# A change to a kernel

A Trainium2 kernel in Tile. Each change is traced through the code before it is run; then its result is given, and at the end why.

## The inputs

From the reference program:

~~~python
D_MODEL = 2048
BATCH = 1
SEQ = 256
DEPTH = 2
N_A_LAYERS = DEPTH // 2
N_B_LAYERS = DEPTH - N_A_LAYERS
CHUNK = 128
A_WIDTH = D_MODEL
A_GROUPS = 8
A_GROUP_DIM = A_WIDTH // A_GROUPS
HEAD_DIM = 64
N_Q_HEADS = D_MODEL // HEAD_DIM
N_KV_HEADS = 4
Q_PER_KV = N_Q_HEADS // N_KV_HEADS
WINDOW = 128
ROPE_THETA = 10000.0
D_FF = 4 * D_MODEL
LN_EPS = 1e-5
DEEPNORM_ALPHA = (2.0 * DEPTH) ** 0.25
DEEPNORM_BETA = (8.0 * DEPTH) ** -0.25
kernel_name = "yoco_sgu_swa_sink_deepnorm_trunk"
_drawn_inputs = setup_inputs
def setup_inputs(seed: int = 0) -> dict:
    key = jax.random.key(seed)
    ks = jax.random.split(key, 20)
    f32 = jnp.float32
    def nrm(k, shape, scale):
        return jax.random.normal(k, shape, f32) * scale
    x = jax.random.normal(ks[0], (BATCH, SEQ, D_MODEL), f32)
    a_w_in = nrm(ks[1], (N_A_LAYERS, D_MODEL, 2 * A_WIDTH), D_MODEL ** -0.5)
    a_b_in = nrm(ks[2], (N_A_LAYERS, 2 * A_WIDTH), 0.02)
    a_ln_v_g = 1.0 + nrm(ks[3], (N_A_LAYERS, A_WIDTH), 0.02)
    a_ln_v_b = nrm(ks[4], (N_A_LAYERS, A_WIDTH), 0.02)
    a_w_s = nrm(ks[5], (N_A_LAYERS, A_GROUPS, CHUNK, CHUNK), CHUNK ** -0.5)
    a_b_s = 1.0 + nrm(ks[6], (N_A_LAYERS, A_GROUPS, CHUNK), 0.1)
    a_w_out = nrm(ks[7], (N_A_LAYERS, A_WIDTH, D_MODEL), DEEPNORM_BETA * A_WIDTH ** -0.5)
    w_k = nrm(ks[8], (D_MODEL, N_KV_HEADS * HEAD_DIM), D_MODEL ** -0.5)
    w_v = nrm(ks[9], (D_MODEL, N_KV_HEADS * HEAD_DIM), DEEPNORM_BETA * D_MODEL ** -0.5)
    kv_w = jnp.concatenate([w_k, w_v], axis=-1)
    kv_b = nrm(ks[10], (2 * N_KV_HEADS * HEAD_DIM,), 0.02)
    b_w_q = nrm(ks[11], (N_B_LAYERS, D_MODEL, N_Q_HEADS * HEAD_DIM), D_MODEL ** -0.5)
    b_b_q = nrm(ks[12], (N_B_LAYERS, N_Q_HEADS * HEAD_DIM), 0.02)
    b_sinks = nrm(ks[13], (N_B_LAYERS, N_Q_HEADS), 1.0)
    b_w_o = nrm(ks[14], (N_B_LAYERS, N_Q_HEADS * HEAD_DIM, D_MODEL),
                DEEPNORM_BETA * (N_Q_HEADS * HEAD_DIM) ** -0.5)
    mlp_w_up = nrm(ks[15], (DEPTH, D_MODEL, D_FF), DEEPNORM_BETA * D_MODEL ** -0.5)
    mlp_w_down = nrm(ks[16], (DEPTH, D_FF, D_MODEL), DEEPNORM_BETA * D_FF ** -0.5)
    ln_g = 1.0 + nrm(ks[17], (DEPTH, 2, D_MODEL), 0.02)
    ln_b = nrm(ks[18], (DEPTH, 2, D_MODEL), 0.02)
    return {"x": x, "a_w_in": a_w_in, "a_b_in": a_b_in, "a_ln_v_g": a_ln_v_g,
            "a_ln_v_b": a_ln_v_b, "a_w_s": a_w_s, "a_b_s": a_b_s, "a_w_out": a_w_out,
            "kv_w": kv_w, "kv_b": kv_b, "b_w_q": b_w_q, "b_b_q": b_b_q,
            "b_sinks": b_sinks, "b_w_o": b_w_o, "mlp_w_up": mlp_w_up,
            "mlp_w_down": mlp_w_down, "ln_g": ln_g, "ln_b": ln_b}
def setup_inputs(seed=0):
    import zlib
    import numpy as np
    out = dict(_drawn_inputs(seed))
    spreads = {}
    factors = {'a_b_in': 8.0,
     'a_ln_v_g': 31.234,
     'a_ln_v_b': 31.882,
     'kv_b': 7.821,
     'b_b_q': 64.0,
     'b_sinks': 8.0,
     'a_b_s': 3.63,
     'b_w_q': 2.919}
    for name, (base, spread) in spreads.items():
        noise = np.random.default_rng([zlib.crc32(name.encode()), seed]).standard_normal(out[name].shape)
        drawn = base * np.exp(spread * noise) if base else spread * noise
        out[name] = __import__('jax').numpy.asarray(drawn.astype(out[name].dtype))
    for name, factor in factors.items():
        out[name] = (out[name] * factor).astype(out[name].dtype)
    return out
~~~

## The kernel

This version passes the check below.

~~~python
from contextlib import ExitStack
import numpy as np
import concourse.bass as bass
import concourse.tile as tile
from concourse import mybir
from concourse._compat import with_exitstack
from concourse.masks import make_identity
F32 = mybir.dt.float32
F32R = mybir.dt.float32r
AF = mybir.ActivationFunctionType
ALU = mybir.AluOpType
AX = mybir.AxisListType
P = 128
S = 256
NT = S // P
D = 2048
NK = D // P
DFF = 4 * D
NFC = DFF // D
HD = 64
NQH = D // HD
NKV = 4
QPK = NQH // NKV
NG = 8
ALPHA = 4.0 ** 0.25
EPS = 1e-5
NEG = -3.0e38
TILE = 1024
RAW_AHEAD = 3
SPLIT_AHEAD = 3
class Weights:
    def __init__(self, nc, pool, tiles):
        self.nc, self.pool, self.tiles = nc, pool, tiles
        self.raw, self.parts = {}, {}
        self.n_raw = self.n_split = self.n_used = 0
    def ahead(self, n_raw, n_split):
        nc = self.nc
        while self.n_split < min(n_split, len(self.tiles)):
            self._load(self.n_split + 1)
            raw = self.raw.pop(self.n_split)
            hi = self.pool.tile([P, TILE], F32R, tag="w_hi", bufs=SPLIT_AHEAD + 1, name="w_hi")
            lo = self.pool.tile([P, TILE], F32R, tag="w_lo", bufs=SPLIT_AHEAD + 1, name="w_lo")
            nc.scalar.copy(out=hi, in_=raw)
            nc.vector.tensor_tensor(out=lo, in0=raw, in1=hi.bitcast(F32), op=ALU.subtract)
            self.parts[self.n_split] = (hi, lo)
            self.n_split += 1
        self._load(n_raw)
    def _load(self, n):
        while self.n_raw < min(n, len(self.tiles)):
            raw = self.pool.tile([P, TILE], F32, tag="w_raw", bufs=RAW_AHEAD + 1, name="w_raw")
            self.nc.sync.dma_start(out=raw, in_=self.tiles[self.n_raw])
            self.raw[self.n_raw] = raw
            self.n_raw += 1
    def get(self):
        n = self.n_used
        self.n_used += 1
        self.ahead(n + 1 + RAW_AHEAD, n + 1 + SPLIT_AHEAD)
        return self.parts.pop(n)
@with_exitstack
def trunk(ctx: ExitStack, tc: tile.TileContext, t, out):
    nc = tc.nc
    const = ctx.enter_context(tc.tile_pool(name="const", bufs=1))
    wpool = ctx.enter_context(tc.tile_pool(name="wpool", bufs=1))
    big = ctx.enter_context(tc.tile_pool(name="big", bufs=1))
    bc = ctx.enter_context(tc.tile_pool(name="bc", bufs=2))
    work = ctx.enter_context(tc.tile_pool(name="work", bufs=2))
    small = ctx.enter_context(tc.tile_pool(name="small", bufs=2))
    psum = ctx.enter_context(tc.tile_pool(name="psum", bufs=2, space=bass.MemoryType.PSUM))
    def tiles_of(name):
        w = t[name]
        return [w[i] for i in range(w.shape[0])]
    weights = Weights(nc, wpool, [
        x for name in ("win_v", "win_u", "wout", "up0", "down0", "kv", "wq", "wo", "up1", "down1")
        for x in ([] if name.startswith("down") else
                  mlp_order(tiles_of(name), tiles_of("down" + name[2:])) if name.startswith("up") else
                  tiles_of(name))
    ])
    ident = const.tile([P, P], F32, name="ident")
    make_identity(nc, ident)
    half = const.tile([P, 1], F32, name="half")
    nc.gpsimd.memset(half, -0.5)
    def load_const(name, shape, eng=None):
        c = const.tile(shape, F32, name=f"c_{name}")
        (eng or nc.gpsimd).dma_start(out=c, in_=t[name])
        return c
    def load_wide(name):
        c = bc.tile([P, D], F32, tag="wide", name=f"b_{name}")
        nc.gpsimd.dma_start(out=c, in_=t[name].partition_broadcast(P))
        return c
    def split(dst_hi, dst_lo, src):
        nc.scalar.copy(out=dst_hi, in_=src)
        nc.vector.tensor_tensor(out=dst_lo, in0=src, in1=dst_hi.bitcast(F32), op=ALU.subtract)
    def rows_product(stat, fillers=None):
        ps = psum.tile([P, NT, 512], F32, tag="mm", name="ps_r")
        for i in range(NK // 2):
            hi, lo = weights.get()
            for j in range(2):
                k = 2 * i + j
                wh, wl = hi[:, j * 512:(j + 1) * 512], lo[:, j * 512:(j + 1) * 512]
                for tok in range(NT):
                    xh = stat[:, k, tok * P:(tok + 1) * P]
                    xl = stat[:, k, S + tok * P:S + (tok + 1) * P]
                    first, last = k == 0, k == NK - 1
                    nc.tensor.matmul(out=ps[:, tok, :], lhsT=xh, rhs=wh, start=first, stop=False)
                    nc.tensor.matmul(out=ps[:, tok, :], lhsT=xh, rhs=wl, start=False, stop=False)
                    nc.tensor.matmul(out=ps[:, tok, :], lhsT=xl, rhs=wh, start=False, stop=last)
            if fillers is not None:
                fillers(i)
        return ps
    def cols_product(stat, fillers=None):
        ps = psum.tile([P, 2, 2 * S], F32, tag="mm", name="ps_c")
        for i in range(NK // 4):
            hi, lo = weights.get()
            for j in range(4):
                k = 4 * i + j
                for b in range(2):
                    w = slice(j * 256 + b * P, j * 256 + (b + 1) * P)
                    first, last = k == 0, k == NK - 1
                    def high():
                        nc.tensor.matmul(out=ps[:, b, :], lhsT=hi[:, w], rhs=stat[:, k, :],
                                         start=first, stop=last)
                    def low():
                        nc.tensor.matmul(out=ps[:, b, 0:S], lhsT=lo[:, w], rhs=stat[:, k, 0:S],
                                         start=False, stop=False)
                    if last:
                        low()
                        high()
                    else:
                        high()
                        low()
            if fillers is not None:
                fillers(i)
        return ps
    def gather_halves(ps, bias=None):
        part = work.tile([P, 2, S], F32, tag="part", name="part")
        if bias is None:
            nc.scalar.copy(out=part, in_=ps[:, :, S:])
        else:
            for b in range(2):
                nc.scalar.activation(out=part[:, b, :], in_=ps[:, b, S:], func=AF.Identity,
                                     bias=bias[:, b:b + 1])
        full = work.tile([P, 2, S], F32, tag="full", name="full")
        nc.vector.tensor_tensor(out=full, in0=ps[:, :, 0:S], in1=part, op=ALU.add)
        return full
    def stats_tile():
        return small.tile([P, NT, 4, 6], F32, tag="stats", name="stats")
    def moments(stats, tok):
        mv = small.tile([P, 2], F32, tag="mv", bufs=4, name="mv")
        nc.vector.bn_aggr(out=mv, in_=stats[:, tok])
        ve = small.tile([P, 1], F32, tag="ve", bufs=4, name="ve")
        nc.vector.tensor_scalar(out=ve, in0=mv[:, 1:2], scalar1=EPS, scalar2=None, op0=ALU.add)
        rstd = small.tile([P, 1], F32, tag="rstd", bufs=4, name="rstd")
        nc.gpsimd.tensor_tensor(out=rstd, in0=ve, in1=half, op=ALU.pow)
        return mv[:, 0:1], rstd
    def norm_transposed(acc, stats, g, b, xT):
        ms = [moments(stats, tok) for tok in range(NT)]
        for q in range(4):
            pt = psum.tile([P, 4, S], F32, tag="aux", name="pt")
            for tok in range(NT):
                mu, rstd = ms[tok]
                a = acc[:, tok, q * 512:(q + 1) * 512]
                nc.vector.tensor_scalar(out=a, in0=a, scalar1=mu, scalar2=rstd,
                                        op0=ALU.subtract, op1=ALU.mult)
                for k in range(4):
                    nc.tensor.transpose(out=pt[:, k, tok * P:(tok + 1) * P],
                                        in_=a[:, k * P:(k + 1) * P], identity=ident)
            for h in range(2):
                f = work.tile([P, 2, S], F32, tag="full", name="f")
                for k in range(2):
                    kk = 4 * q + 2 * h + k
                    nc.vector.tensor_scalar(out=f[:, k, :], in0=pt[:, 2 * h + k, :],
                                            scalar1=g[:, kk:kk + 1], scalar2=b[:, kk:kk + 1],
                                            op0=ALU.mult, op1=ALU.add)
                kk = slice(4 * q + 2 * h, 4 * q + 2 * h + 2)
                split(xT[:, kk, 0:S], xT[:, kk, S:], f)
    def norm_rows(x, g, b):
        for q in range(4):
            s = slice(q * 512, (q + 1) * 512)
            wide = [P, NT, 512]
            nc.vector.tensor_tensor(out=x[:, :, s], in0=x[:, :, s],
                                    in1=g[:, s].unsqueeze(1).to_broadcast(wide), op=ALU.mult)
            nc.vector.tensor_tensor(out=x[:, :, s], in0=x[:, :, s],
                                    in1=b[:, s].unsqueeze(1).to_broadcast(wide), op=ALU.add)
    def residual(acc, ps, n, stats, scale):
        s = slice(n * 512, (n + 1) * 512)
        for tok in range(NT):
            nc.vector.scalar_tensor_tensor(out=acc[:, tok, s], in0=acc[:, tok, s], scalar=scale,
                                           in1=ps[:, tok, :], op0=ALU.mult, op1=ALU.add)
            if stats is not None:
                nc.vector.bn_stats(out=stats[:, tok, n, :], in_=acc[:, tok, s])
    def mlp(x, xT, g0, b0):
        stats = stats_tile()
        for fc in range(NFC):
            hT = big.tile([P, NK, 2 * S], F32R, tag="hT", name="hT")
            for c in range(NK // 2):
                ps = cols_product(xT)
                full = gather_halves(ps)
                nc.vector.scalar_tensor_tensor(out=full, in0=full, scalar=0.0, in1=full,
                                               op0=ALU.max, op1=ALU.mult)
                split(hT[:, 2 * c:2 * c + 2, 0:S], hT[:, 2 * c:2 * c + 2, S:], full)
                if fc == 0 and c == 1:
                    norm_rows(x, g0, b0)
            for n in range(4):
                ps = rows_product(hT)
                residual(x, ps, n, stats if fc == NFC - 1 else None, ALPHA if fc == 0 else 1.0)
        return stats
    x = big.tile([P, NT, D], F32, tag="xa", name="x")
    xT = big.tile([P, NK, 2 * S], F32R, tag="xT", name="xT")
    ln_c = load_const("ln_c", [P, 6, NK])
    with tc.tile_pool(name="gating", bufs=1) as gp:
        raw = gp.tile([P, NK, S], F32, tag="uT", name="raw")
        for q in range(8):
            s = slice(2 * q, 2 * q + 2)
            (nc.scalar if q % 2 else nc.gpsimd).dma_start(out=raw[:, s, :], in_=t["xT"][:, s, :])
            if q == 0:
                weights.ahead(2, 1)
            split(xT[:, s, 0:S], xT[:, s, S:], raw[:, s, :])
        bv = []
        for n in range(4):
            bv.append(gp.tile([P, 512], F32, tag="bv", bufs=2, name="bv"))
            nc.gpsimd.dma_start(out=bv[n], in_=t["b_in_v"][:, n * 512:(n + 1) * 512].partition_broadcast(P))
        lnv_g = load_wide("lnv_g")
        lnv_b = load_wide("lnv_b")
        bu = gp.tile([P, NK], F32, name="bu")
        nc.gpsimd.dma_start(out=bu, in_=t["b_in_u"])
        bs = gp.tile([P, NG * P], F32, name="bs")
        nc.gpsimd.dma_start(out=bs, in_=t["b_s"].partition_broadcast(P))
        wsT = gp.tile([P, NG, P], F32, name="wsT")
        nc.gpsimd.dma_start(out=wsT, in_=t["w_sT"])
        nc.gpsimd.affine_select(out=wsT, in_=wsT, compare_op=ALU.is_ge, fill=0.0, base=0,
                                pattern=[[0, NG], [1, P]], channel_multiplier=-1)
        nc.gpsimd.dma_start(out=x, in_=t["x"].rearrange("(b p) d -> p b d", p=P))
        v = gp.tile([P, NT, D], F32, name="v")
        vstats = stats_tile()
        for n in range(4):
            ps = rows_product(xT)
            s = slice(n * 512, (n + 1) * 512)
            for tok in range(NT):
                tmp = work.tile([P, 512], F32, tag="part", name="tmp")
                nc.vector.tensor_tensor(out=tmp, in0=ps[:, tok, :], in1=bv[n], op=ALU.add)
                nc.scalar.activation(out=v[:, tok, s], in_=tmp, func=AF.Gelu)
                nc.vector.bn_stats(out=vstats[:, tok, n, :], in_=v[:, tok, s])
        def norm_v():
            for tok in range(NT):
                mu, rstd = moments(vstats, tok)
                for q in range(4):
                    s = slice(q * 512, (q + 1) * 512)
                    nc.vector.scalar_tensor_tensor(out=v[:, tok, s], in0=v[:, tok, s], scalar=mu,
                                                   in1=lnv_g[:, s], op0=ALU.subtract, op1=ALU.mult)
                    nc.vector.scalar_tensor_tensor(out=v[:, tok, s], in0=v[:, tok, s], scalar=rstd,
                                                   in1=lnv_b[:, s], op0=ALU.mult, op1=ALU.add)
        uT = gp.tile([P, NK, S], F32, tag="uT", name="uT")
        yT = big.tile([P, NK, 2 * S], F32R, tag="hT", name="yT")
        def gate(g):
            ps = psum.tile([P, 2, NT, P], F32, tag="aux", name="ps_g")
            for b in range(2):
                for c in range(NT):
                    d = (2 * g + b) * P
                    nc.tensor.matmul(out=ps[:, b, c, :], lhsT=v[:, c, d:d + P], rhs=wsT[:, g, :],
                                     start=True, stop=True)
            sg = work.tile([P, 2 * NT, P], F32, tag="part", name="sg")
            nc.vector.tensor_tensor(
                out=sg, in0=ps.rearrange("p b c i -> p (b c) i"),
                in1=bs[:, g * P:(g + 1) * P].unsqueeze(1).to_broadcast([P, 2 * NT, P]), op=ALU.add)
            y = work.tile([P, 2, S], F32, tag="full", name="y")
            nc.vector.tensor_tensor(out=y, in0=sg.rearrange("p (b c) i -> p b (c i)", b=2),
                                    in1=uT[:, 2 * g:2 * g + 2, :], op=ALU.mult)
            split(yT[:, 2 * g:2 * g + 2, 0:S], yT[:, 2 * g:2 * g + 2, S:], y)
        for c in range(NK // 2):
            ps = cols_product(xT)
            full = gather_halves(ps)
            for b in range(2):
                kk = 2 * c + b
                nc.scalar.activation(out=uT[:, kk, :], in_=full[:, b, :], func=AF.Gelu,
                                     bias=bu[:, kk:kk + 1])
            if c == 0:
                norm_v()
            if c >= 2:
                gate(c - 2)
        gate(6)
        gate(7)
    stats = stats_tile()
    g0, b0 = load_wide("ln_g00"), load_wide("ln_b00")
    for n in range(4):
        residual(x, rows_product(yT), n, stats, ALPHA)
    xT = big.tile([P, NK, 2 * S], F32R, tag="xT", name="xT1")
    norm_transposed(x, stats, ln_c[:, 0], ln_c[:, 1], xT)
    stats = mlp(x, xT, g0, b0)
    g0, b0 = load_wide("ln_g01"), load_wide("ln_b01")
    xT = big.tile([P, NK, 2 * S], F32R, tag="xT", name="xT2")
    norm_transposed(x, stats, ln_c[:, 2], ln_c[:, 3], xT)
    with tc.tile_pool(name="attn", bufs=2) as attn:
        cos = attn.tile([P, S], F32, bufs=1, name="cos")
        nc.gpsimd.dma_start(out=cos, in_=t["cos"])
        sin = attn.tile([P, S], F32, bufs=1, name="sin")
        nc.gpsimd.dma_start(out=sin, in_=t["sin"])
        bk = attn.tile([P, 2], F32, bufs=1, name="bk")
        nc.gpsimd.dma_start(out=bk, in_=t["b_k"])
        bq = attn.tile([P, NK], F32, bufs=1, name="bq")
        nc.gpsimd.dma_start(out=bq, in_=t["b_q"])
        bvv = attn.tile([P, NKV * HD], F32, bufs=1, name="bvv")
        nc.gpsimd.dma_start(out=bvv, in_=t["b_v"].partition_broadcast(P))
        sink = attn.tile([P, NQH], F32, bufs=1, name="sink")
        nc.gpsimd.dma_start(out=sink, in_=t["sinks"].partition_broadcast(P))
        mask = attn.tile([P, 2 * P], F32, bufs=1, name="mask")
        nc.gpsimd.memset(mask, 0.0)
        nc.gpsimd.affine_select(out=mask, in_=mask, compare_op=ALU.is_gt, fill=NEG, base=0,
                                pattern=[[1, 2 * P]], channel_multiplier=-1)
        nc.gpsimd.affine_select(out=mask, in_=mask, compare_op=ALU.is_ge, fill=NEG, base=P,
                                pattern=[[-1, 2 * P]], channel_multiplier=1)
        def rope(ps, bias, out_, scale):
            full = gather_halves(ps, bias)
            swap = attn.tile([P, 2, S], F32, tag="swap", name="swap")
            for q in range(4):
                src, dst = slice((q ^ 1) * 32, (q ^ 1) * 32 + 32), slice(q * 32, q * 32 + 32)
                if q % 2:
                    nc.scalar.copy(out=swap[dst], in_=full[src])
                else:
                    nc.vector.tensor_copy(out=swap[dst], in_=full[src])
            both = [P, 2, S]
            for a, table in ((full, cos), (swap, sin)):
                nc.vector.scalar_tensor_tensor(out=a, in0=a, scalar=scale,
                                               in1=table.unsqueeze(1).to_broadcast(both),
                                               op0=ALU.mult, op1=ALU.mult)
            nc.vector.tensor_tensor(out=out_, in0=full, in1=swap, op=ALU.add)
        kr = attn.tile([P, 2, S], F32, bufs=1, name="kr")
        rope(cols_product(xT), bk, kr, 1.0)
        kT = attn.tile([P, NKV, S], F32, bufs=1, name="kT")
        for g in range(NKV):
            src = kr[(g % 2) * HD:(g % 2 + 1) * HD, g // 2, :]
            nc.vector.tensor_copy(out=kT[0:HD, g, :], in_=src)
            nc.scalar.copy(out=kT[HD:P, g, :], in_=src)
        ps = psum.tile([P, NT, 512], F32, tag="mm", name="ps_v")
        for i in range(NK // 4):
            hi, lo = weights.get()
            for j in range(4):
                k = 4 * i + j
                wh, wl = hi[:, j * 256:(j + 1) * 256], lo[:, j * 256:(j + 1) * 256]
                for tok in range(NT):
                    o = ps[:, tok, 0:256]
                    xh = xT[:, k, tok * P:(tok + 1) * P]
                    xl = xT[:, k, S + tok * P:S + (tok + 1) * P]
                    first, last = k == 0, k == NK - 1
                    nc.tensor.matmul(out=o, lhsT=xh, rhs=wh, start=first, stop=False)
                    nc.tensor.matmul(out=o, lhsT=xh, rhs=wl, start=False, stop=False)
                    nc.tensor.matmul(out=o, lhsT=xl, rhs=wh, start=False, stop=last)
        vv = attn.tile([P, NT, NKV * HD], F32, bufs=1, name="vv")
        nc.vector.tensor_tensor(out=vv, in0=ps[:, :, 0:256],
                                in1=bvv.unsqueeze(1).to_broadcast([P, NT, NKV * HD]), op=ALU.add)
        oT = big.tile([P, NK, 2 * S], F32R, tag="hT", name="oT")
        def attention(g, qT):
            units = [(0, 0, 8, 1), (1, 0, 4, 2), (1, 4, 4, 2)]
            st = {}
            def scores(u):
                n, h0, nh, nb = units[u]
                sc = psum.tile([P, 1024], F32, tag="aux", name="sc")
                w = nb * P
                for h in range(h0, h0 + nh):
                    r = slice((h % 2) * HD, (h % 2 + 1) * HD)
                    i = (h % 2) * (nh // 2) + (h - h0) // 2
                    nc.tensor.matmul(out=sc[:, i * w:(i + 1) * w],
                                     lhsT=qT[r, h // 2, n * P:(n + 1) * P], rhs=kT[r, g, 0:w],
                                     start=True, stop=True)
                p = attn.tile([P, nh, w], F32, tag="p", name="p")
                m = mask[:, 2 * P - w:].unsqueeze(1).to_broadcast([P, nh, w])
                nc.vector.tensor_tensor(out=p, in0=sc.rearrange("p (h k) -> p h k", h=nh), in1=m,
                                        op=ALU.add)
                sk = sink[:, g * QPK + h0:g * QPK + h0 + nh].rearrange("p (j r) -> p r j", r=2)
                top = small.tile([P, nh], F32, tag="top", bufs=3, name="top")
                nc.vector.reduce_max(out=top, in_=p, axis=AX.X)
                top2 = top.rearrange("p (r j) -> p r j", r=2)
                nc.vector.tensor_tensor(out=top2, in0=top2, in1=sk, op=ALU.max)
                es = small.tile([P, nh], F32, tag="es", bufs=3, name="es")
                nc.vector.tensor_tensor(out=es.rearrange("p (r j) -> p r j", r=2), in0=sk, in1=top2,
                                        op=ALU.subtract)
                nc.vector.tensor_scalar(out=top, in0=top, scalar1=-1.0, scalar2=None, op0=ALU.mult)
                den = small.tile([P, nh], F32, tag="den", bufs=3, name="den")
                for i in range(nh):
                    nc.scalar.activation(out=p[:, i, :], in_=p[:, i, :], func=AF.Exp,
                                         bias=top[:, i:i + 1], accum_out=den[:, i:i + 1])
                nc.scalar.activation(out=es, in_=es, func=AF.Exp)
                rinv = small.tile([P, nh], F32, tag="rinv", bufs=3, name="rinv")
                nc.vector.tensor_tensor(out=rinv, in0=den, in1=es, op=ALU.add)
                nc.vector.reciprocal(out=rinv, in_=rinv)
                st["p", u], st["rinv", u] = p, rinv
            def flip(u):
                n, h0, nh, nb = units[u]
                p = st["p", u]
                ps = psum.tile([P, 8, P], F32, tag="aux", name="ps_p")
                for i in range(nh):
                    for b in range(nb):
                        nc.tensor.transpose(out=ps[:, i * nb + b, :], in_=p[:, i, b * P:(b + 1) * P],
                                            identity=ident)
                pT = attn.tile([P, 8, P], F32, tag="pT", name="pT")
                nc.scalar.copy(out=pT[:, 0:4, :], in_=ps[:, 0:4, :])
                nc.vector.tensor_copy(out=pT[:, 4:8, :], in_=ps[:, 4:8, :])
                st["pT", u] = pT
            def values(u):
                n, h0, nh, nb = units[u]
                pT = st["pT", u]
                if h0 == 0:
                    st["o", n] = attn.tile([P, QPK, HD], F32, tag="o", name="o")
                ps = psum.tile([P, nh, HD], F32, tag="aux", name="ps_o")
                for h in range(nh):
                    i = (h % 2) * (nh // 2) + h // 2
                    for b in range(nb):
                        nc.tensor.matmul(out=ps[:, h, :], lhsT=pT[:, i * nb + b, :],
                                         rhs=vv[:, b, g * HD:(g + 1) * HD],
                                         start=b == 0, stop=b == nb - 1)
                r = st["rinv", u].rearrange("p (r j) -> p j r", r=2)
                nc.vector.tensor_tensor(
                    out=st["o", n][:, h0:h0 + nh, :].rearrange("p (j r) d -> p j r d", r=2),
                    in0=ps.rearrange("p (j r) d -> p j r d", r=2),
                    in1=r.unsqueeze(3).to_broadcast([P, nh // 2, 2, HD]), op=ALU.mult)
            def turn(n):
                ps = psum.tile([P, 4, P], F32, tag="aux", name="ps_t")
                o = st["o", n].rearrange("p h d -> p (h d)")
                for b in range(4):
                    nc.tensor.transpose(out=ps[:, b, :], in_=o[:, b * P:(b + 1) * P], identity=ident)
                s = slice(n * P, (n + 1) * P)
                split(oT[:, 4 * g:4 * g + 4, s], oT[:, 4 * g:4 * g + 4, S + n * P:S + (n + 1) * P], ps)
            return [lambda: scores(0), lambda: scores(1), lambda: flip(0), lambda: scores(2),
                    lambda: values(0), lambda: flip(1), lambda: turn(0), lambda: values(1),
                    lambda: flip(2), lambda: values(2), lambda: turn(1)]
        steps = []
        def do_step(_):
            for _ in range(2):
                if steps:
                    steps.pop(0)()
        for g in range(NKV):
            qT = attn.tile([P, 4, S], F32, tag="qT", name="qT")
            for c in range(2):
                ps = cols_product(xT, do_step)
                rope(ps, bq[:, 4 * g + 2 * c:4 * g + 2 * c + 2], qT[:, 2 * c:2 * c + 2, :], HD ** -0.5)
            while steps:
                steps.pop(0)()
            if g == 0:
                norm_rows(x, g0, b0)
            steps = attention(g, qT)
        stats = stats_tile()
        g0, b0 = load_wide("ln_g10"), load_wide("ln_b10")
        for n in range(4):
            residual(x, rows_product(oT, do_step if n == 0 else None), n, stats, ALPHA)
    xT = big.tile([P, NK, 2 * S], F32R, tag="xT", name="xT3")
    norm_transposed(x, stats, ln_c[:, 4], ln_c[:, 5], xT)
    stats = mlp(x, xT, g0, b0)
    g0, b0 = load_wide("ln_g11"), load_wide("ln_b11")
    for tok in range(NT):
        mu, rstd = moments(stats, tok)
        for q in range(4):
            s = slice(q * 512, (q + 1) * 512)
            a = x[:, tok, s]
            nc.vector.scalar_tensor_tensor(out=a, in0=a, scalar=mu, in1=g0[:, s],
                                           op0=ALU.subtract, op1=ALU.mult)
            nc.vector.scalar_tensor_tensor(out=a, in0=a, scalar=rstd, in1=b0[:, s],
                                           op0=ALU.mult, op1=ALU.add)
            nc.sync.dma_start(out=out[tok * P:(tok + 1) * P, s], in_=a)
def mlp_order(up, down):
    n_up, n_down = len(up) // NFC, len(down) // NFC
    order = []
    for fc in range(NFC):
        order += up[fc * n_up:(fc + 1) * n_up] + down[fc * n_down:(fc + 1) * n_down]
    return order
def row_tiles(w):
    k, n = w.shape
    return w.reshape(k // 256, 2, P, n // 512, 512).transpose(3, 0, 2, 1, 4).reshape(-1, P, TILE)
def col_tiles(w):
    k, n = w.shape
    return w.reshape(k // 512, 4, P, n // 256, 256).transpose(3, 0, 2, 1, 4).reshape(-1, P, TILE)
def by_partition(v):
    return v.reshape(-1, P).T
def tables():
    f32 = np.float32
    freq = f32(10000.0) ** (-np.arange(0, HD, 2, dtype=f32) / f32(HD))
    ang = np.arange(S, dtype=f32)[:, None] * freq[None, :]
    cos, sin = np.cos(ang).T, np.sin(ang).T
    return np.concatenate([cos] * 4).astype(f32), np.concatenate([-sin, sin] * 2).astype(f32)
def layout(i):
    a = {k: np.asarray(v) for k, v in i.items()}
    x = a["x"][0]
    d = {"x": x, "xT": x.reshape(S, NK, P).transpose(2, 1, 0)}
    d["win_v"], d["win_u"] = row_tiles(a["a_w_in"][0][:, D:]), col_tiles(a["a_w_in"][0][:, :D])
    d["wout"] = row_tiles(a["a_w_out"][0])
    kv, kb = a["kv_w"], NKV * HD
    d["kv"] = np.concatenate([col_tiles(kv[:, :kb]), col_tiles(kv[:, kb:])])
    d["wq"], d["wo"] = col_tiles(a["b_w_q"][0]), row_tiles(a["b_w_o"][0])
    for l in range(2):
        d[f"up{l}"] = col_tiles(a["mlp_w_up"][l])
        d[f"down{l}"] = np.concatenate(
            [row_tiles(a["mlp_w_down"][l][fc * D:(fc + 1) * D]) for fc in range(NFC)])
    d["b_in_v"], d["b_in_u"] = a["a_b_in"][:, D:], by_partition(a["a_b_in"][0, :D])
    d["lnv_g"], d["lnv_b"] = a["a_ln_v_g"], a["a_ln_v_b"]
    d["b_s"] = a["a_b_s"].reshape(1, NG * P)
    d["w_sT"] = a["a_w_s"][0].transpose(2, 0, 1)
    g, b = a["ln_g"], a["ln_b"]
    d["ln_c"] = np.stack([by_partition(v) for v in (g[0, 0], b[0, 0], g[0, 1], b[0, 1], g[1, 0], b[1, 0])], 1)
    for l in range(2):
        for s in range(2):
            d[f"ln_g{l}{s}"], d[f"ln_b{l}{s}"] = g[l, s][None], b[l, s][None]
    d["cos"], d["sin"] = tables()
    d["b_k"], d["b_v"] = by_partition(a["kv_b"][:kb]), a["kv_b"][None, kb:]
    d["b_q"] = by_partition(a["b_b_q"][0])
    d["sinks"] = a["b_sinks"]
    return {k: np.ascontiguousarray(v) for k, v in d.items()}
def kernel(**inputs):
    import concourse.bacc as bacc
    from concourse.bass_utils import run_bass_kernel_spmd
    arrays = layout(inputs)
    nc = bacc.Bacc("TRN2", target_bir_lowering=False, num_devices=1)
    t = {k: nc.dram_tensor(f"in_{k}", v.shape, mybir.dt.from_np(v.dtype), kind="ExternalInput").ap()
         for k, v in arrays.items()}
    out = nc.dram_tensor("out", (S, D), F32, kind="ExternalOutput").ap()
    with tile.TileContext(nc) as tc:
        trunk(tc, t, out)
    r = run_bass_kernel_spmd(nc, [{f"in_{k}": v for k, v in arrays.items()}], core_ids=[0])
    return r.results[0]["out"].reshape(1, S, D)
~~~

## The check

Each version is built for the chip and then run in the instruction-level simulator with its race detector on. The run must end, and the outputs must be finite and agree with the reference within bounds. A version can fail by a data race, a semaphore race, a deadlock, NaN or inf, wrong values, a read of memory that it has not written, or a refusal by the build. The simulator fills memory that was never written with NaN and refuses most reads of bytes that still belong to an earlier tile. Tile gives a tile its slot at its first write; tiles of one tag take their slots in the order in which the code first writes them, while other ready work may be reordered; a deadlock over slots is found when the kernel is built.

## Change 1, to the kernel above

~~~diff
--- before.py
+++ after.py
@@ -29,28 +29,38 @@
 RAW_AHEAD = 3
 SPLIT_AHEAD = 3
 class Weights:
-    def __init__(self, nc, pool, tiles):
-        self.nc, self.pool, self.tiles = nc, pool, tiles
+    def __init__(self, tc, pool, tiles):
+        self.tc, self.nc, self.pool, self.tiles = tc, tc.nc, pool, tiles
+        self.others = []
         self.raw, self.parts = {}, {}
         self.n_raw = self.n_split = self.n_used = 0
     def ahead(self, n_raw, n_split):
         nc = self.nc
         while self.n_split < min(n_split, len(self.tiles)):
-            self._load(self.n_split + 1)
+            self.load(self.n_split + 1)
             raw = self.raw.pop(self.n_split)
             hi = self.pool.tile([P, TILE], F32R, tag="w_hi", bufs=SPLIT_AHEAD + 1, name="w_hi")
             lo = self.pool.tile([P, TILE], F32R, tag="w_lo", bufs=SPLIT_AHEAD + 1, name="w_lo")
-            nc.scalar.copy(out=hi, in_=raw)
-            nc.vector.tensor_tensor(out=lo, in0=raw, in1=hi.bitcast(F32), op=ALU.subtract)
+            for s in self.pieces(self.n_split):
+                nc.scalar.copy(out=hi[:, s], in_=raw[:, s])
+                nc.vector.tensor_tensor(out=lo[:, s], in0=raw[:, s], in1=hi[:, s].bitcast(F32),
+                                        op=ALU.subtract)
             self.parts[self.n_split] = (hi, lo)
             self.n_split += 1
-        self._load(n_raw)
-    def _load(self, n):
+        self.load(n_raw)
+    def pieces(self, n):
+        return [slice(0, TILE // 2), slice(TILE // 2, TILE)] if n == 0 else [slice(0, TILE)]
+    def load(self, n):
         while self.n_raw < min(n, len(self.tiles)):
             raw = self.pool.tile([P, TILE], F32, tag="w_raw", bufs=RAW_AHEAD + 1, name="w_raw")
-            self.nc.sync.dma_start(out=raw, in_=self.tiles[self.n_raw])
+            for s in self.pieces(self.n_raw):
+                self.dma(raw[:, s], self.tiles[self.n_raw][:, s])
             self.raw[self.n_raw] = raw
             self.n_raw += 1
+            if self.others:
+                self.dma(*self.others.pop(0))
+    def dma(self, out, in_):
+        self.tc.keep_in_program_order(self.nc.sync.dma_start(out=out, in_=in_))
     def get(self):
         n = self.n_used
         self.n_used += 1
@@ -69,7 +79,7 @@
     def tiles_of(name):
         w = t[name]
         return [w[i] for i in range(w.shape[0])]
-    weights = Weights(nc, wpool, [
+    weights = Weights(tc, wpool, [
         x for name in ("win_v", "win_u", "wout", "up0", "down0", "kv", "wq", "wo", "up1", "down1")
         for x in ([] if name.startswith("down") else
                   mlp_order(tiles_of(name), tiles_of("down" + name[2:])) if name.startswith("up") else
@@ -79,6 +89,8 @@
     make_identity(nc, ident)
     half = const.tile([P, 1], F32, name="half")
     nc.gpsimd.memset(half, -0.5)
+    warm = const.tile([P, 1], F32, name="warm")
+    nc.scalar.activation(out=warm, in_=half, func=AF.Gelu)
     def load_const(name, shape, eng=None):
         c = const.tile(shape, F32, name=f"c_{name}")
         (eng or nc.gpsimd).dma_start(out=c, in_=t[name])
@@ -206,38 +218,46 @@
         return stats
     x = big.tile([P, NT, D], F32, tag="xa", name="x")
     xT = big.tile([P, NK, 2 * S], F32R, tag="xT", name="xT")
-    ln_c = load_const("ln_c", [P, 6, NK])
     with tc.tile_pool(name="gating", bufs=1) as gp:
         raw = gp.tile([P, NK, S], F32, tag="uT", name="raw")
         for q in range(8):
-            s = slice(2 * q, 2 * q + 2)
-            (nc.scalar if q % 2 else nc.gpsimd).dma_start(out=raw[:, s, :], in_=t["xT"][:, s, :])
-            if q == 0:
-                weights.ahead(2, 1)
-            split(xT[:, s, 0:S], xT[:, s, S:], raw[:, s, :])
-        bv = []
+            for k in ([slice(0, 1), slice(1, 2)] if q == 0 else [slice(2 * q, 2 * q + 2)]):
+                weights.dma(raw[:, k, :], t["xT"][:, k, :])
+                if k.start == 0:
+                    weights.load(1)
+                split(xT[:, k, 0:S], xT[:, k, S:], raw[:, k, :])
+            weights.ahead(q + 2, q + 1 if q < SPLIT_AHEAD else 0)
+        bv = gp.tile([P, D], F32, name="bv")
         for n in range(4):
-            bv.append(gp.tile([P, 512], F32, tag="bv", bufs=2, name="bv"))
-            nc.gpsimd.dma_start(out=bv[n], in_=t["b_in_v"][:, n * 512:(n + 1) * 512].partition_broadcast(P))
-        lnv_g = load_wide("lnv_g")
-        lnv_b = load_wide("lnv_b")
+            s = slice(n * 512, (n + 1) * 512)
+            weights.others.append((bv[:, s], t["b_in_v"][:, s].partition_broadcast(P)))
+        bs = gp.tile([P, NG * P], F32, name="bs")
+        wsT = gp.tile([P, NG, P], F32, name="wsT")
+        lnv_g = bc.tile([P, D], F32, tag="wide", name="lnv_g")
+        lnv_b = bc.tile([P, D], F32, tag="wide", name="lnv_b")
         bu = gp.tile([P, NK], F32, name="bu")
-        nc.gpsimd.dma_start(out=bu, in_=t["b_in_u"])
-        bs = gp.tile([P, NG * P], F32, name="bs")
-        nc.gpsimd.dma_start(out=bs, in_=t["b_s"].partition_broadcast(P))
-        wsT = gp.tile([P, NG, P], F32, name="wsT")
-        nc.gpsimd.dma_start(out=wsT, in_=t["w_sT"])
-        nc.gpsimd.affine_select(out=wsT, in_=wsT, compare_op=ALU.is_ge, fill=0.0, base=0,
-                                pattern=[[0, NG], [1, P]], channel_multiplier=-1)
-        nc.gpsimd.dma_start(out=x, in_=t["x"].rearrange("(b p) d -> p b d", p=P))
+        ln_c = const.tile([P, 6, NK], F32, name="ln_c")
+        weights.others.append((wsT, t["w_sT"]))
+        for w, name in ((lnv_g, "lnv_g"), (lnv_b, "lnv_b")):
+            for s in (slice(0, D // 2), slice(D // 2, D)):
+                weights.others.append((w[:, s], t[name][:, s].partition_broadcast(P)))
+        weights.others.append((bu, t["b_in_u"]))
+        weights.others.append((bs, t["b_s"].partition_broadcast(P)))
+        for b in range(NT):
+            for s in (slice(0, D // 2), slice(D // 2, D)):
+                weights.others.append((x[:, b, s], t["x"][b * P:(b + 1) * P, s]))
+        weights.others.append((ln_c, t["ln_c"]))
         v = gp.tile([P, NT, D], F32, name="v")
         vstats = stats_tile()
         for n in range(4):
             ps = rows_product(xT)
+            if n == 0:
+                nc.gpsimd.affine_select(out=wsT, in_=wsT, compare_op=ALU.is_ge, fill=0.0, base=0,
+                                        pattern=[[0, NG], [1, P]], channel_multiplier=-1)
             s = slice(n * 512, (n + 1) * 512)
             for tok in range(NT):
                 tmp = work.tile([P, 512], F32, tag="part", name="tmp")
-                nc.vector.tensor_tensor(out=tmp, in0=ps[:, tok, :], in1=bv[n], op=ALU.add)
+                nc.vector.tensor_tensor(out=tmp, in0=ps[:, tok, :], in1=bv[:, s], op=ALU.add)
                 nc.scalar.activation(out=v[:, tok, s], in_=tmp, func=AF.Gelu)
                 nc.vector.bn_stats(out=vstats[:, tok, n, :], in_=v[:, tok, s])
         def norm_v():
~~~

### Trace

1. Hunks in order.
   - `Weights` takes `tc`. Tile 0 is loaded and split in two halves of 512 columns (tags w_raw, w_hi, w_lo, 4 slots each).
   - All weight DMAs go through `dma`, which calls `keep_in_program_order` on the sync queue. After each newly loaded tile, `load` pops one entry of `others`.
   - `warm` [128,1]: a new Gelu activation over `half`.
   - `raw` (activation transpose) moves to `weights.dma`. The first chunk is cut in two, and `weights.ahead(q + 2, ...)` follows each q.
   - `bv` becomes one [128,2048] tile. bv, wsT, lnv_g, lnv_b, bu, bs, x and ln_c are filled through `others` instead of by gpsimd DMAs.
   - `affine_select` on wsT moves into the n loop, under `if n == 0`. The add reads `bv[:, s]`.

2. Tile 0 pieces. `pieces(0)` gives 0:512 and 512:1024, for both the load and the split. Together they cover all 1024 columns of raw, hi and lo. `rows_product` reads hi 0:512 for j=0 and 512:1024 for j=1. This closes.

3. `warm`. `half` is written by the gpsimd memset in the line above, and Tile orders the read after it. Input and output are SBUF fp32 [128,1], and nothing reads `warm`. This closes.

4. Load counts in the q loop, by hand.
   - q=0: `load(1)` gives tile 0. `ahead(2, 1)` splits 0, then loads tile 1.
   - q=1: `ahead(3, 2)` splits 1 and loads tile 2.
   - q=2: `ahead(4, 3)` splits 2 and loads tile 3.
   - q=3 to q=7: `ahead(5, 0)` to `ahead(9, 0)` load tiles 4, 5, 6, 7, 8 and split nothing.
   - At the end n_raw = 9 and n_split = 3. `others` is empty throughout, because its first append comes after the loop, so nothing is popped.

5. Can the w_raw ring deadlock? Four slots hold tiles 3 to 6 after q=5, so tile 7 (q=6) needs the slot of tile 3. Its split is coded later, in the first `get()`. The q=7 activation DMA sits behind tile 7 on sync.
   - Split 3 reads only raw 3, which is already loaded, and takes the fourth hi/lo slots, which are free. It does not need the q=7 chunk, so as ready work it can be scheduled ahead of the q=7 split.
   - Tile 7 then gets its slot, and the q=7 chunk follows.
   - Tile 8 needs split 4, which needs hi/lo slot 0. That slot is released after the matmuls of i=0, which read xT k=0 and 1, loaded by the first two chunk DMAs. Nothing behind tile 8 on sync is needed for that.
   - No cycle closes on the printed lines. What `keep_in_program_order` does beyond fixing the order of these DMAs is not printed.

6. The first pops. `get()` number n calls `ahead(n + 4, n + 4)`.
   - For n = 0 to 5 the targets are 4 to 9, and n_raw is already 9, so neither `load` call adds a tile. Nothing pops.
   - get 6: target 10, tile 9 loads, and entry 0 pops (bv 0:512).
   - get 7: target 11, tile 10 loads, and entry 1 pops (bv 512:1024).
   - `rows_product` makes NK // 2 = 8 gets, so n=0 ends with get 7, and exactly two entries have been issued.

7. Entry order: 0–3 bv, 4 wsT, 5–6 lnv_g, 7–8 lnv_b, 9 bu, 10 bs, 11–14 x, 15 ln_c. Entry e is issued at get 6+e.
   - bv: the n=0 add needs entry 0 (get 6). n=1 needs entry 1 (get 7). n=2 and n=3 need entries 2 and 3 (gets 8 and 9). Each is written before its read.
   - ln_c is last, at get 21, and win_v alone has 32 gets. lnv, bu, bs, x and ln_c are all issued before `norm_v`, the gates or the residual read them. These close.

8. wsT. Who writes it before `affine_select(out=wsT, in_=wsT, ...)`? The line stands after `rows_product` of n=0, under `if n == 0`. The DMA of wsT is entry 4, issued at get 10, the third get of n=1. The old code had `dma_start(out=wsT, in_=t["w_sT"])` directly in front of the select. Now no instruction coded before the select writes wsT.
   - Tile derives dependencies from the access history in code order. The select therefore has no producer to wait for, and the later DMA waits for the select, not the reverse.
   - The select reads all [128, 8, 128] fp32 of wsT. Elements with i below the partition index get the fill 0.0, and the remaining ones pass from memory that no instruction of this tile has written.
   - wsT is a tile of its own tag in `gating`, and its slot is given at this first write, so its input bytes are unwritten under that name. The read is a fault by itself.

9. Consequence after that read. At get 10 the DMA overwrites all of wsT with raw `w_sT`, which `layout` builds by transposing `a_w_s` without masking. `gate` then multiplies with an untriangular matrix. Had the read been tolerated, the select's result would be replaced in full, so garbage from step 8 would not reach the output, but the gating would use non-causal weights and give finite wrong values.

10. Remaining places.
   - lnv_g and lnv_b take the two `wide` slots, first written in order at gets 11 and 13. The later ln_g00 and ln_b00 reuse them after `norm_v`. This closes.
   - `uT` reuses the slot of `raw` (one buffer) after the splits read it, and the sync DMAs writing `raw` are already coded before those splits.
   - Space with gating open: weights 49152, big 81920, bc 16384, work 16384/2 = 8192, and gating uT, v, bv, bs, wsT 16384+16384+8192+4096+4096 = 49152 plus bu 64. const is about 960 and small about 1152. The sum is 206976 bytes. The Trainium skill puts usable SBUF at about 208 KiB per partition, 212992 bytes, so it fits.
   - Sync DMAs move no PSUM and cast nothing, and the element counts of every pair match: x halves are [128,1024] on both sides, and wsT is [128,8,128].

11. Weighing. Step 8 holds on every schedule, because the select precedes the only DMA of wsT in code order. It is met long before the wrong gating of step 9 could be compared. The slot pressure of step 5 resolves by reordering and is only a residual risk at build. The forecast is a read of never-written memory by the `affine_select` on wsT. Wrong values would follow only if that read were let through.

Verdict before the run: it reads memory that it has not written, or goes out of bounds (chance of passing: 3 in 100).

### Result

The version read memory that it had not written, or went out of bounds.

~~~text
RuntimeError: Attempt to read data for sbuf tensor wsT_153 (id: 29) accessed memory that's uninitialized
~~~

## Trying a fix

Step 8 of the trace found this: the message names `wsT`, and `affine_select` under `if n == 0` reads it before entry 4 of `others` writes it at get 10. The repair here places the select after that get and before `gate`; `n == 1` ends with get 15.

~~~diff
--- before.py
+++ after.py
@@ -252,5 +252,5 @@
         for n in range(4):
             ps = rows_product(xT)
-            if n == 0:
+            if n == 1:
                 nc.gpsimd.affine_select(out=wsT, in_=wsT, compare_op=ALU.is_ge, fill=0.0, base=0,
                                         pattern=[[0, NG], [1, P]], channel_multiplier=-1)
~~~

The DMA of `wsT` at get 10 is now coded before the select, which waits for it, reads written bytes and leaves the masked weights for `gate`. Entries 0 to 3 still precede the adds that read `bv`, and no tile or byte is added. The remaining risk is the fixed order of the sync DMAs against the w_raw slots; a build that schedules the splits as ready work avoids it, and the first run got as far as a read in the simulator. Chance of passing: 91 in 100.

The patched version passed the check.

The run confirms that the select coded after get 10 reads written bytes and that the outputs agree with the reference; the patched version was not run on a chip. The patch cures the fault and keeps the whole change, giving up only the select's earlier place. The select stays a line in the n loop that depends on the count of pops; it could instead stand after that loop, before `gate`. The slot order named as the remaining risk built.

## Why change 1 failed

Tile takes dependencies from the order in which the code writes the accesses, so a read coded before a tile's only load has no producer, and the load waits for the read instead. That rule comes from the language and the code. Before the change the load stood directly in front of the select.

A chip would likely be harmed too (not run): by that order the later DMA leaves the unmasked `w_sT` in the tile, and `gate` multiplies with it.

The trace in hindsight. The forecast was right. Step 8 decided it, on the counts of steps 4, 6 and 7, which recount correctly, as does the space sum of step 10.

Step 5 left open what `keep_in_program_order` does and leaned on split 3 being scheduled ahead of the q=7 split. The patched version keeps those lines, so the build and the simulator accept them. Step 9's unmasked weights are a consequence of the same misplacement, and the patched version does not have them, since its select comes after the DMA. The failing run stopped at the select's read; the pass of the patched version bears out step 7 on the bv reads in the simulator, and step 10 on the space.

To carry over. When a change turns a direct load into an entry of a queue drained by later calls, count which call issues each entry and check that it is coded before the first read, in-place operations such as `affine_select` included.
